# A change to a kernel

A Trainium2 kernel in raw Bass for eight cores. Each change is traced through the code before it is run; then its result is given, and at the end why.

## The inputs

From the reference program:

~~~python
D_MODEL = 1024
BATCH = 8
SEQ = 2048
DEPTH = 2
N_MIXERS = 2
GMLP_CHUNK = 128
GMLP_WIDTH = 2 * D_MODEL
GMLP_GROUPS = 8
GMLP_GROUP_DIM = GMLP_WIDTH // GMLP_GROUPS
N_HEADS = 8
HEAD_DIM = D_MODEL // N_HEADS
MOBA_BLOCK = 256
MOBA_TOPK = 3
MOBA_QCHUNK = 16
ROPE_THETA = 10000.0
D_FF = 2816
CONV_WIDTH = 3
EPS = 1e-6
NEG_INF = -1e30
N_A_LAYERS = (DEPTH + 1) // 2
N_B_LAYERS = DEPTH // 2
def setup_inputs(seed: int = 0) -> dict:
    key = jax.random.key(seed)
    ks = jax.random.split(key, 16)
    f32 = jnp.float32
    nrm = lambda k, shape, s: jax.random.normal(k, shape, f32) * s
    return {
        "x": nrm(ks[0], (BATCH, SEQ, D_MODEL), 1.0),
        "mix_norm": 1.0 + nrm(ks[1], (DEPTH, D_MODEL), 0.05),
        "a_w_in": nrm(ks[2], (N_A_LAYERS, D_MODEL, 2 * GMLP_WIDTH), D_MODEL ** -0.5),
        "a_v_gain": 1.0 + nrm(ks[3], (N_A_LAYERS, GMLP_WIDTH), 0.05),
        "a_w_s": nrm(ks[4], (N_A_LAYERS, GMLP_GROUPS, GMLP_CHUNK, GMLP_CHUNK), GMLP_CHUNK ** -0.5),
        "a_b_s": 1.0 + nrm(ks[5], (N_A_LAYERS, GMLP_GROUPS, GMLP_CHUNK), 0.1),
        "a_w_out": nrm(ks[6], (N_A_LAYERS, GMLP_WIDTH, D_MODEL), GMLP_WIDTH ** -0.5),
        "b_w_qkv": nrm(ks[7], (N_B_LAYERS, D_MODEL, 3 * D_MODEL), D_MODEL ** -0.5),
        "b_w_o": nrm(ks[8], (N_B_LAYERS, D_MODEL, D_MODEL), D_MODEL ** -0.5),
        "ffn_norm": 1.0 + nrm(ks[9], (DEPTH, D_MODEL), 0.05),
        "ffn_w_up": nrm(ks[10], (DEPTH, D_MODEL, 2 * D_FF), D_MODEL ** -0.5),
        "ffn_conv_w": nrm(ks[11], (DEPTH, CONV_WIDTH, 2 * D_FF), CONV_WIDTH ** -0.5),
        "ffn_conv_b": nrm(ks[12], (DEPTH, 2 * D_FF), 0.02),
        "ffn_w_down": nrm(ks[13], (DEPTH, D_FF, D_MODEL), D_FF ** -0.5),
        "final_norm": 1.0 + nrm(ks[14], (D_MODEL,), 0.05),
    }
~~~

## The kernel

This version passes the check below. Parts that the changes do not touch are left out, as marked.

~~~python
import numpy as np
import concourse.bass as bass
import concourse.mybir as mybir
from concourse.bass_utils import run_bass_kernel_spmd
F32 = mybir.dt.float32
BF16 = mybir.dt.bfloat16
I32 = mybir.dt.int32
AF = mybir.ActivationFunctionType
ALU = mybir.AluOpType
AX = mybir.AxisListType
D = 1024
SEQ = 2048
NB = 8
DFF = 2816
EPS = 1e-6
ROPE_THETA = 10000.0
BIG = 3.0e38
SLOTS = 4
C_GAIN = 0
C_VG = 40
C_CW = 56
C_CB = C_CW + 264
C_WS = C_CB + 88
C_BB = C_WS + 1024
NCONST = C_BB + 1024
def slab_defs():
# ... lines 27 to 32 left out
    for dc in range(8):
# ... lines 34 to 40 left out
    for h in range(8):
        d[f"Wqk{h}"] = 8 * 2 * 128
        d[f"Wvh{h}"] = 8 * 128
    for hg in range(2):
        for dh in range(2):
            d[f"Wob{hg}_{dh}"] = 4 * 4 * 128
    return d
def slab_offsets():
    offs = {}
    o = 0
    for k, n in slab_defs().items():
        offs[k] = (o, n)
        o += n
    return offs, o
class Signal:
    def __init__(self, nc, name, steps, by=1):
        self.sem = nc.alloc_semaphore(name)
        self.at = {step: by * (n + 1) for n, step in enumerate(steps)}
        self.last = by * len(self.at)
NORMS = (0, 2, 1, 3, 4)
HALVES = range(2)
TILES = range(4)
CHUNKS = range(8)
HEADS = range(8)
STEPS = [(t, n) for t in TILES for n in range(2 * t + 2)]
NS = len(STEPS)
UNITS = [("k", 0), ("k", 1), ("k", 2), ("k", 3), ("q", 2), ("q", 3), ("q", 0), ("q", 1), ("v", 0), ("v", 1), ("v", 2), ("v", 3)]
AHEAD = 2
def first_col(t, n):
    return 256 if n == 2 * t + 1 else 0
def masked_cols(t, n):
    if t < 2 or n > 2 * t:
        return None
    return (256, 512) if n == 2 * t else (0, 512)
def chunks_in(h, i):
    if h == 7:
        return []
    first = i + sum(STEPS[k][1] == 0 for k in range(i))
    return [first, first + 1] if STEPS[i][1] == 0 else [first]
OUT_IN_LAST = {4: (0, 0, 2), 5: (0, 2, 4), 6: (0, 4, 6), 7: (0, 6, 7), 8: (0, 7, 8),
               9: (1, 0, 2), 10: (1, 2, 4), 11: (1, 4, 5), 12: (1, 5, 6), 13: (1, 6, 7), 14: (1, 7, 8),
               15: (2, 0, 2), 16: (2, 2, 4), 17: (2, 4, 6), 18: (2, 6, 7), 19: (2, 7, 8)}
def extras_in(h, i):
    x = []
    if i == 0 and h == 0:
        x.append(("flip", 0))
    if i == (1 if h == 7 else 0) and h not in (0, 4):
        x.append(("out", h - 1, 3))
    if i == 3:
        x.append(("out", h, 0))
    if i == 8:
        x.append(("out", h, 1))
    if i == (13 if h == 7 else 15):
        x.append(("out", h, 2))
    if h < 7 and i == 13:
        x.append(("gate", h + 1))
    if h < 7 and i == 17:
        x.append(("flip", h + 1))
    if h == 7 and i in OUT_IN_LAST:
        tt, a, b = OUT_IN_LAST[i]
        x += [("wo", 1, tt, dc) for dc in range(a, b)]
    return x
def extras_behind(h):
    if h % 4 != 3:
        return []
    early = [("wo", 0, tt, dc) for tt in range(3) for dc in range(8)] if h == 3 else []
    return early + [("out", h, 3)] + [("wo", h // 4, 3, dc) for dc in range(8)]
def bank_users():
    order = [("unit", 0, u) for u in range(12)] + [("gate", 0)]
    for h in range(8):
        for i in range(NS):
            order += [("unit", h + 1, c // 2) for c in chunks_in(h, i) if c % 2 == 0]
            order += extras_in(h, i)
        order += extras_behind(h)
    bank, before, last = {}, {}, {}
    b = 1
    for user in order:
        b = user[2] % 2 if user[0] == "unit" else 1 - b
        bank[user], before[user], last[b] = b, last.get(b), user
    return bank, before
BANK, BEFORE = bank_users()
def bank_done_before(h, i):
    t, n = STEPS[i]
    if n == 2 * t + 1:
        return h, t, 0
    if n == 0 and t > 0:
        return h, t - 1, 1
    if n == 0 and h > 0:
        return h - 1, 3, 1
    return None
def step_ahead(h, i, by):
    g = h * NS + i + by
    return (g // NS, g % NS) if g < 8 * NS else None
def slab_order():
    seq = []
# ... lines 136 to 139 left out
    def ffn(l):
        for G in range(2):
            yield from (("Wup%d_%d" % (l, G * 11 + j), 0) for j in range(11))
            yield from (("Wd%d_%d_%d" % (l, G, dc), 0) for dc in CHUNKS)
    seq += ffn(0)
    for h in HEADS:
        seq += [("Wqk%d" % h, 0), ("Wvh%d" % h, 0)]
        if h == 4:
# ... lines 148 to 151 left out
def build_nc():
    nc = bass.Bass("TRN2", target_bir_lowering=False)
    offs, WTOT = slab_offsets()
    xT_d = nc.dram_tensor("xT", [8, 128, SEQ], F32, kind="ExternalInput").ap()
    consts_d = nc.dram_tensor("consts", [128, NCONST], F32, kind="ExternalInput").ap()
    wts_d = nc.dram_tensor("wts", [128, WTOT], F32, kind="ExternalInput").ap()
    out_d = nc.dram_tensor("outT", [8, 128, SEQ], F32, kind="ExternalOutput").ap()
    tab_d = nc.dram_tensor("ropetab", [2, 128, SEQ], F32, kind="Internal").ap()
    mask_d = nc.dram_tensor("maskrows", [8, 8, 1024], BF16, kind="Internal").ap()
    SB_LIMIT = 227328
    sb_off = [16512]
    def alloc(name, shape, dt, at=None):
        n = 2 if dt == BF16 else 4
        for s_ in shape[1:]:
            n *= s_
        off = sb_off[0] if at is None else at
        off = (off + 63) // 64 * 64
        assert off + n <= SB_LIMIT, (name, off, n)
        t = nc.alloc_sbuf_tensor_at(name, list(shape), dt, offset=off)
        if at is None:
            sb_off[0] = off + n
        return t
# ... lines 174 to 177 left out
    ident = alloc("ident", [128, 128], BF16)
# ... lines 179 to 183 left out
    ARENA = sb_off[0]
# ... lines 185 to 205 left out
    R = 3
# ... lines 207 to 212 left out
    attnT = alloc("attnT", [128, 4, SEQ], BF16)
# ... lines 214 to 237 left out
    an = alloc("an", [128, 2, 2, 2, 128], BF16, at=late + 4096)
    cm = alloc("cm", [128, 2, 256], BF16, at=wsb_at)
    pair = [nc.alloc_psum_tensor("pair%d" % i, [128, 2, 512], F32) for i in range(2)]
    single = [nc.alloc_psum_tensor("pb%d" % i, [128, 512], F32) for i in range(4, 8)]
# ... lines 242 to 244 left out
    O_STEP = 132
    def sig(name, steps, by=1):
        return Signal(nc, name, steps, by)
    SLABS = slab_order()
    SLAB_AT = {key: i for i, key in enumerate(SLABS)}
    w_landed = [sig("w_landed%d" % s, [i for i in range(len(SLABS)) if i % SLOTS == s], 16) for s in range(SLOTS)]
    def slab(name, turn=0):
        i = SLAB_AT[(name, turn)]
        return wslots[i % SLOTS], w_landed[i % SLOTS].sem, w_landed[i % SLOTS].at[i]
# ... lines 254 to 259 left out
    iota_done = sig("iota_done", ["io_f", "pcol", "tpos", "cm", "blk"])
    setup = sig("setup", ["ident", "ones", "eps", "msk", "wsb", "half", "freq0", "sign"]
                + ["%s%d" % (w, i) for w in ("sin", "cos") for i in range(6)] + ["signed", "cm", "elig", "negb", "ones_v0", "ones_v1"])
    table = sig("table", ["freq", "sin", "cos"])
    sq_act = sig("sq_act", [(g, c) for g in NORMS for c in (0, 2, 4, 6)])
    sq_dve = sig("sq_dve", [(g, c) for g in NORMS for c in (1, 3, 5, 7)])
    stat_mm = sig("stat_mm", [(g, c, tt) for g in NORMS for c in CHUNKS for tt in TILES])
    rs_ln = sig("rs_ln", [(g, tt) for g in NORMS for tt in TILES])
    rs_ok = sig("rs_ok", [(g, tt) for g in NORMS for tt in TILES])
    y_ok = sig("y_ok", [(g, tt, c) for g in NORMS[:-1] for tt in TILES for c in CHUNKS])
    fin_ok = sig("fin_ok", [(c, tt) for c in CHUNKS for tt in TILES])
    VB = [(half, vb, ch) for half in HALVES for vb in range(4) for ch in CHUNKS]
    UT = [(half, fc, tt) for half in HALVES for fc in range(16) for tt in range(2)]
    WO = [(half, dc, tt) for half in HALVES for dc in CHUNKS for tt in range(2)]
# ... lines 274 to 278 left out
    LG = [(l, G) for l in range(2) for G in range(2)]
    UP = [(l, G, n) for l, G in LG for n in range(44)]
    DN = [(l, G, dc, tt) for l, G in LG for dc in CHUNKS for tt in TILES]
# ... lines 282 to 287 left out
    HU = [(h, u) for h in HEADS for u in range(12)]
    RU = [(h, u) for h in HEADS for u in range(8)]
    ST = [(h, i) for h in HEADS for i in range(NS)]
    OB = [(h, t, x) for h in HEADS for t in TILES for x in range(2)]
    OT = [(h, t) for h in HEADS for t in TILES]
    WB = [(hg, tt, dc) for hg in range(2) for tt in TILES for dc in CHUNKS]
    unit_mm = sig("unit_mm", HU)
    r1_ok, rope_ok = sig("r1_ok", RU), sig("rope_ok", RU)
    r2_ok = sig("r2_ok", RU, 2)
    vh_ok = sig("vh_ok", [(h, u) for h in HEADS for u in range(8, 12)])
    km_sum, km_ok, gate_mm, flip_mm, mrow_ok = (sig(n, HEADS) for n in ("km_sum", "km_ok", "gate_mm", "flip_mm", "mrow_ok"))
    gate = sig("gate", [(h, w) for h in HEADS for w in ("gm", "cmp", "rank", "sel", "nm")])
    mask_out = sig("mask_out", HEADS, 16)
    mask_in2, mask_in3 = sig("mask_in2", HEADS, 32), sig("mask_in3", HEADS, 32)
    score_mm, p_exp, pv_mm = sig("score_mm", ST), sig("p_exp", ST), sig("pv_mm", ST)
    p_own = sig("p_own", [(h, i) for h, i in ST if STEPS[i][1] >= 2 * STEPS[i][0]])
    p_sel = sig("p_sel", [(h, i) for h, i in ST if masked_cols(*STEPS[i])])
    rec_ok, an_ok = sig("rec_ok", OB), sig("an_ok", OB)
    turn_mm, at_ok = sig("turn_mm", OT), sig("at_ok", OT)
    wb_mm, wb_add = sig("wb_mm", WB), sig("wb_add", WB)
    slab_done = {}
    for half in HALVES:
        for vb in range(4):
            for kh in range(2):
                slab_done["Wv%d_%d" % (vb, kh), half] = (v_mm, (half, vb, 7))
        for fc in range(16):
            slab_done["Wu%d" % fc, half] = (u_mm, (half, fc, 1))
        for dc in CHUNKS:
            slab_done["Wo%d" % dc, half] = (wo_mm, (half, dc, 1))
    for l, G in LG:
        for j in range(11):
            slab_done["Wup%d_%d" % (l, G * 11 + j), 0] = (up_mm, (l, G, 4 * j + 3, "u"))
        for dc in CHUNKS:
            slab_done["Wd%d_%d_%d" % (l, G, dc), 0] = (dn_mm, (l, G, dc, 3))
    for h in HEADS:
        slab_done["Wqk%d" % h, 0] = (unit_mm, (h, 7))
        slab_done["Wvh%d" % h, 0] = (unit_mm, (h, 11))
    for hg in range(2):
        for dh in range(2):
            slab_done["Wob%d_%d" % (hg, dh), 0] = (wb_mm, (hg, 3, dh * 4 + 3))
    before_norm = {2: wo_add, 1: dn_add, 3: wb_add, 4: dn_add}
    h_done = {2: wo_add.last, 1: dn_add.at[0, 1, 7, 3], 3: wb_add.last, 4: dn_add.last}
    def ts(tt):
        return slice(tt * 512, (tt + 1) * 512)
    def gain(g, c):
        return cst[:, C_GAIN + g * 8 + c:C_GAIN + g * 8 + c + 1]
    def cw(l, chunk, k):
        o = C_CW + (l * 44 + chunk) * 3 + k
        return cst[:, o:o + 1]
    def cb(l, chunk):
        o = C_CB + l * 44 + chunk
        return cst[:, o:o + 1]
    def bank_of(*user):
        return a_bank[BANK[user]]
    scale = float(128 ** -0.5)
    def pe_norm(e, g):
        if g in before_norm:
            e.wait_ge(before_norm[g].sem, h_done[g])
        else:
            e.wait_ge(setup.sem, setup.at["ones"])
        for c in CHUNKS:
            if c % 2 == 0:
                e.wait_ge(sq_act.sem, sq_act.at[g, c])
            else:
                e.wait_ge(sq_dve.sem, sq_dve.at[g, c])
            for tt in TILES:
                e.matmul(pb[tt], lhsT=ones[:, :], rhs=sqb[:, c % 2, ts(tt)], start=c == 0, stop=c == 7).then_inc(stat_mm.sem, 1)
    def pe_gmlp(e):
        for half in HALVES:
            for vb in range(4):
# ... lines 358 to 362 left out
                for ch in CHUNKS:
# ... lines 364 to 371 left out
                    for k in CHUNKS:
                        mm = e.matmul(pb[ch], lhsT=yT[:, k, t0:t0 + 128], rhs=wv[k // 4][:, k % 4, :], start=k == 0, stop=k == 7)
                    mm.then_inc(v_mm.sem, 1)
            for fc in range(16):
                wt, landed, value = slab("Wu%d" % fc, half)
                wu = wt[:, 0:1024].rearrange("p (k c) -> p k c", k=8)
                e.wait_ge(landed, value)
                for tt in range(2):
# ... lines 380 to 384 left out
                    for k in CHUNKS:
                        mm = e.matmul(bu[:, :], lhsT=wu[:, k, :], rhs=yT[:, k, ts(half * 2 + tt)], start=k == 0, stop=k == 7)
                    mm.then_inc(u_mm.sem, 1)
                    if fc >= 2:
                        e.wait_ge(t1_ok.sem, t1_ok.at[half, fc - 2, tt])
# ... lines 390 to 394 left out
                    for c4 in range(4):
                        mm = e.matmul(bs[:, c4 * 128:(c4 + 1) * 128], lhsT=vtm[:, tt * 4 + c4, fc * 128:(fc + 1) * 128],
                                      rhs=wsb[:, fc // 2, :], start=True, stop=True)
                    mm.then_inc(s_mm.sem, 1)
            for dc in CHUNKS:
                wt, landed, value = slab("Wo%d" % dc, half)
                wo = wt[:, 0:2048].rearrange("p (k c) -> p k c", k=16)
                e.wait_ge(landed, value)
                for tt in range(2):
# ... lines 404 to 408 left out
                    for k in range(16):
                        mm = e.matmul(pb[m % 8], lhsT=wo[:, k, :], rhs=uT[:, k, ts(tt)], start=k == 0, stop=k == 15)
                    mm.then_inc(wo_mm.sem, 1)
    def pe_ffn(e, l):
        g = 2 + l
        for G in range(2):
            for j in range(11):
                wt, landed, value = slab("Wup%d_%d" % (l, G * 11 + j))
                wu = wt[:, 0:2048].rearrange("p (k b c) -> p k b c", k=8, b=2)
                e.wait_ge(landed, value)
                for tt in TILES:
                    n = 4 * j + tt
                    if G == 0 and j == 0:
                        e.wait_ge(rs_ln.sem, rs_ln.at[g, 3])
                        e.wait_ge(y_ok.sem, y_ok.at[g, tt, 7])
                    for b, w in enumerate("gu"):
                        bank = (2 * n + b) % 8
                        if n >= 4:
                            e.wait_ge(evac.sem, evac.at[l, G, n - 4, "t" + w])
                        elif G == 1:
                            e.wait_ge(dn_add.sem, dn_add.at[l, 0, 6 + bank // 4, bank % 4])
                        for k in CHUNKS:
                            mm = e.matmul(pb[bank], lhsT=wu[:, k, b, :], rhs=yT[:, k, ts(tt)], start=k == 0, stop=k == 7)
                        mm.then_inc(up_mm.sem, 1)
            for dc in CHUNKS:
                wt, landed, value = slab("Wd%d_%d_%d" % (l, G, dc))
                wd = wt[:, 0:1408].rearrange("p (k c) -> p k c", k=11)
                e.wait_ge(landed, value)
                for tt in TILES:
                    m = 4 * dc + tt
                    if dc == 0:
                        e.wait_ge(act_ok.sem, act_ok.at[l, G, 40 + tt])
                    if dc >= 2:
                        e.wait_ge(dn_add.sem, dn_add.at[l, G, dc - 2, tt])
                    for k in range(11):
                        mm = e.matmul(pb[m % 8], lhsT=wd[:, k, :], rhs=actT[:, k, ts(tt)], start=k == 0, stop=k == 10)
                    mm.then_inc(dn_mm.sem, 1)
    def pe_take(e, *user):
        before = BEFORE[user]
        if before is None:
            return
        what, at = before[0], before[1:]
        if what == "unit" and at[1] < 8:
            e.wait_ge(r1_ok.sem, r1_ok.at[at])
        elif what == "unit":
            e.wait_ge(vh_ok.sem, vh_ok.at[at])
        elif what == "gate":
            e.wait_ge(gate.sem, gate.at[at[0], "gm"])
        elif what == "flip":
            e.wait_ge(mrow_ok.sem, mrow_ok.at[at[0]])
        elif what == "out":
            e.wait_ge(at_ok.sem, at_ok.at[at])
        else:
            e.wait_ge(wb_add.sem, wb_add.at[at])
    def pe_chunk(e, h, c):
        u, half = c // 2, c % 2
        kind, tt = UNITS[u]
        bank = bank_of("unit", h, u)
        if c == 0:
            wt, landed, value = slab("Wqk%d" % h)
            e.wait_ge(landed, value)
        if c == 16:
            wt, landed, value = slab("Wvh%d" % h)
            e.wait_ge(landed, value)
        if half == 0:
            if h == 0 and kind != "v":
                e.wait_ge(rs_ln.sem, rs_ln.at[1, 3])
                e.wait_ge(y_ok.sem, y_ok.at[1, tt, 7])
            pe_take(e, "unit", h, u)
        if kind == "v":
            wvh = slab("Wvh%d" % h)[0][:, 0:1024].rearrange("p (k c) -> p k c", k=8)
            for c4 in range(2 * half, 2 * half + 2):
                tch = tt * 4 + c4
                for k in CHUNKS:
                    mm = e.matmul(bank[:, c4 * 128:(c4 + 1) * 128], lhsT=yT[:, k, tch * 128:(tch + 1) * 128], rhs=wvh[:, k, :],
                                  start=k == 0, stop=k == 7)
        else:
            wqk = slab("Wqk%d" % h)[0][:, 0:2048].rearrange("p (k b c) -> p k b c", k=8, b=2)
            for k in range(4 * half, 4 * half + 4):
                mm = e.matmul(bank[:, :], lhsT=wqk[:, k, "qk".index(kind), :], rhs=yT[:, k, ts(tt)], start=k == 0, stop=k == 7)
        if half == 1:
            mm.then_inc(unit_mm.sem, 1)
    def pe_gate(e, h):
        pe_take(e, "gate", h)
        e.wait_ge(km_ok.sem, km_ok.at[h])
        for a in range(8):
            mm = e.matmul(bank_of("gate", h)[:, a * 8:(a + 1) * 8], lhsT=qT[h % 2][:, (8 + a) * 128:(9 + a) * 128], rhs=kmb[:, :],
                          start=True, stop=True)
        mm.then_inc(gate_mm.sem, 1)
    def pe_flip_mask(e, h):
        pe_take(e, "flip", h)
        e.wait_ge(gate.sem, gate.at[h, "nm"])
        rows = bank_of("flip", h)[0:8, :].bitcast(BF16)
        for a in range(8):
            mm = e.transpose(rows[:, a * 128:(a + 1) * 128], nm[:, a, :], ident[:, :])
        mm.then_inc(flip_mm.sem, 1)
    def pe_turn_out(e, h, t):
        pe_take(e, "out", h, t)
        e.wait_ge(an_ok.sem, an_ok.at[h, t, 1])
        turned = bank_of("out", h, t)[:, :].bitcast(BF16)
        for ql in range(4):
            mm = e.transpose(turned[:, ql * 128:(ql + 1) * 128], an[:, t % 2, ql // 2, ql % 2, :], ident[:, :])
        mm.then_inc(turn_mm.sem, 1)
    def pe_wo(e, hg, tt, dc):
        wt, landed, value = slab("Wob%d_%d" % (hg, dc // 4))
        wo = wt[:, (dc % 4) * 512:(dc % 4 + 1) * 512].rearrange("p (k c) -> p k c", k=4)
        if tt == 0 and dc % 4 == 0:
            e.wait_ge(landed, value)
        if dc == 0:
            e.wait_ge(at_ok.sem, at_ok.at[hg * 4 + 3, tt])
        pe_take(e, "wo", hg, tt, dc)
        for k in range(4):
            mm = e.matmul(bank_of("wo", hg, tt, dc)[:, :], lhsT=wo[:, k, :], rhs=attnT[:, k, ts(tt)], start=k == 0, stop=k == 3)
        mm.then_inc(wb_mm.sem, 1)
    def pe_extra(e, what, *at):
        if what == "gate":
            pe_gate(e, *at)
        elif what == "flip":
            pe_flip_mask(e, *at)
        elif what == "out":
            pe_turn_out(e, *at)
        else:
            pe_wo(e, *at)
    def pe_score(e, h, i):
        t, n = STEPS[i]
        c0, s, g = first_col(t, n), h % 2, h * NS + i
        if i == 0:
            e.wait_ge(rope_ok.sem, rope_ok.at[h, 7])
        if g >= 2:
            e.wait_ge(p_exp.sem, p_exp.at[(g - 2) // NS, (g - 2) % NS])
        for j in range(2):
            kt = 2 * n + j
            mm = e.matmul(pair[g % 2][:, j, c0:512], lhsT=kT[s][:, kt * 128:(kt + 1) * 128],
                          rhs=qT[s][:, t * 512 + c0:(t + 1) * 512], start=True, stop=True)
        mm.then_inc(score_mm.sem, 1)
    def pe_pv(e, h, i):
        t, n = STEPS[i]
        s, p = h % 2, pT[(h * NS + i) % 3]
        if masked_cols(t, n):
            e.wait_ge(p_sel.sem, p_sel.at[h, i])
        elif n >= 2 * t:
            e.wait_ge(p_own.sem, p_own.at[h, i])
        else:
            e.wait_ge(p_exp.sem, p_exp.at[h, i])
        if n == 2 * t:
            e.wait_ge(vh_ok.sem, vh_ok.at[h, 8 + t])
        for x in range(2):
            if n == 0 and h * 4 + t > 0:
                before = h * 4 + t - 1
                e.wait_ge(an_ok.sem, an_ok.at[before // 4, before % 4, x])
            for j in range(2):
                kt = 2 * n + j
                for qi in range(2):
                    ql = 2 * x + qi
                    if kt <= 4 * t + ql:
                        mm = e.matmul(o_bank[x][:, qi * O_STEP:qi * O_STEP + 129], lhsT=p[:, j, ql * 128:(ql + 1) * 128],
                                      rhs=vh[s][:, kt, 0:129], start=kt == 0 and qi == 0, stop=kt == 4 * t + ql, skip_group_check=True)
        mm.then_inc(pv_mm.sem, 1)
    def pe_attn(e):
        for c in range(24):
            pe_chunk(e, 0, c)
        pe_gate(e, 0)
        for i in range(AHEAD):
            pe_score(e, 0, i)
        for h in HEADS:
            for i in range(NS):
                ahead = step_ahead(h, i, AHEAD)
# ... lines 576 to 584 left out
    def act_norm(e, g):
        for c in (0, 2, 4, 6):
# ... lines 587 to 591 left out
            if c >= 2:
                e.wait_ge(stat_mm.sem, stat_mm.at[g, c - 2, 3])
            e.activation(out=sqb[:, 0, :], in_=hT[:, c, :], func=AF.Square).then_inc(sq_act.sem, 1)
        for tt in TILES:
            e.wait_ge(stat_mm.sem, stat_mm.at[g, 7, tt])
            if g == 0 and tt == 0:
                e.wait_ge(setup.sem, setup.at["eps"])
            e.activation(out=rs[:, ts(tt)], in_=pb[tt], func=AF.Ln, scale=1.0 / D, bias=epst[:, :]).then_inc(rs_ln.sem, 1)
            e.wait_ge(rs_ln.sem, rs_ln.at[g, tt])
            e.activation(out=rs[:, ts(tt)], in_=rs[:, ts(tt)], func=AF.Exp, scale=-0.5).then_inc(rs_ok.sem, 1)
    def act_tables(e):
        e.wait_ge(setup.sem, setup.at["sign"])
        e.activation(out=s_pcol[:, 2:3], in_=s_pcol[:, 2:3], func=AF.Exp, scale=-float(np.log(ROPE_THETA)) / 64.0).then_inc(table.sem, 1)
        for w, dst in (("sin", s_sin), ("cos", s_cos)):
            e.wait_ge(setup.sem, setup.at[w + "5"])
            e.activation(out=dst[:, :], in_=dst[:, :], func=AF.Sin).then_inc(table.sem, 1)
    def act_gmlp(e):
        for half in HALVES:
# ... lines 610 to 613 left out
            for vb in range(4):
                for ch in CHUNKS:
                    e.wait_ge(v_mm.sem, v_mm.at[half, vb, ch])
                    v = vtm[:, ch, vb * 512:(vb + 1) * 512]
                    e.activation(out=v, in_=pb[ch], func=AF.Gelu_apprx_tanh).then_inc(v_gelu.sem, 1)
                    e.wait_ge(v_gelu.sem, v_gelu.at[half, vb, ch])
                    e.activation(out=junk[:, :], in_=v, func=AF.Square, accum_out=ssq[:, ch, vb:vb + 1]).then_inc(v_sq.sem, 1)
            e.wait_ge(ss_sum.sem, ss_sum.at[half])
            e.activation(out=rv[:, :], in_=ss[:, :], func=AF.Sqrt, scale=1.0 / 2048, bias=epst[:, :]).then_inc(rv_sqrt.sem, 1)
            for fc in range(16):
                for tt in range(2):
                    e.wait_ge(u_mm.sem, u_mm.at[half, fc, tt])
                    e.activation(out=uT[:, fc, ts(tt)], in_=pb[(4 * fc + 2 * tt) % 8], func=AF.Gelu_apprx_tanh).then_inc(u_gelu.sem, 1)
    def act_ffn(e, l):
        for G in range(2):
            for n in range(44):
                j, tt, i = n // 4, n % 4, (44 * G + n) % R
                jj, c0 = G * 11 + j, 2 + 512 * (n % 4)
                for b, w, a, t, chunk in ((0, "g", ag, tg, jj), (1, "u", au, tu, 22 + jj)):
                    bank = pb[(2 * n + b) % 8]
                    e.wait_ge(up_mm.sem, up_mm.at[l, G, n, w])
                    if n >= 3:
                        e.wait_ge(tap.sem, tap.at[l, G, n - 3, w + "0"])
                    elif G == 1:
                        e.wait_ge(tap.sem, tap.at[l, 0, 43, w + "0"])
                    e.activation(out=a[:, c0:c0 + 512], in_=bank[:, :], func=AF.Copy).then_inc(evac.sem, 1)
                    if n >= 3:
                        e.wait_ge(act_ok.sem, act_ok.at[l, G, n - 3])
                    elif G == 1:
                        e.wait_ge(act_ok.sem, act_ok.at[l, 0, 41 + n])
                    e.activation(out=t[:, i, :], in_=bank[:, :], func=AF.Identity, scale=cw(l, chunk, 2), bias=cb(l, chunk)).then_inc(evac.sem, 1)
                if n > 0:
                    act_gate(e, l, G, n - 1)
            act_gate(e, l, G, 43)
    def act_gate(e, l, G, n):
        i = (44 * G + n) % R
        e.wait_ge(tap.sem, tap.at[l, G, n, "g0"])
        e.activation(out=tg[:, i, :], in_=tg[:, i, :], func=AF.Gelu_apprx_tanh).then_inc(gate_gelu.sem, 1)
    def act_unit(e, h, u):
        kind, tt = UNITS[u]
        if kind == "v":
            e.wait_ge(unit_mm.sem, unit_mm.at[h, u])
            e.activation(out=vh[h % 2][:, tt * 4:(tt + 1) * 4, 0:128], in_=bank_of("unit", h, u)[:, :].rearrange("p (a c) -> p a c", a=4),
                         func=AF.Copy).then_inc(vh_ok.sem, 1)
    def act_exp(e, h, i):
        c0, g = first_col(*STEPS[i]), h * NS + i
        e.wait_ge(score_mm.sem, score_mm.at[h, i])
        if g >= 3:
            e.wait_ge(pv_mm.sem, pv_mm.at[(g - 3) // NS, (g - 3) % NS])
        e.activation(out=pT[g % 3][:, :, c0:512], in_=pair[g % 2][:, :, c0:512], func=AF.Exp, scale=scale).then_inc(p_exp.sem, 1)
    def act_turned(e, h, t):
        e.wait_ge(turn_mm.sem, turn_mm.at[h, t])
        if h == 4:
            e.wait_ge(wb_mm.sem, wb_mm.at[0, t, 7])
        e.activation(out=attnT[:, h % 4, ts(t)], in_=bank_of("out", h, t)[:, :].bitcast(BF16)[:, 0:512], func=AF.Copy).then_inc(at_ok.sem, 1)
    def act_attn(e):
        for u in range(12):
            act_unit(e, 0, u)
        for i in range(AHEAD):
            act_exp(e, 0, i)
        for h in HEADS:
            for i in range(NS):
                ahead = step_ahead(h, i, AHEAD)
                if ahead:
                    act_exp(e, *ahead)
                for c in chunks_in(h, i):
                    if c % 2 == 1:
                        act_unit(e, h + 1, c // 2)
                for extra in extras_in(h, i):
                    if extra[0] == "out":
                        act_turned(e, *extra[1:])
            for extra in extras_behind(h):
                if extra[0] == "out":
                    act_turned(e, *extra[1:])
    def dve_setup(e):
        e.wait_ge(iota_done.sem, iota_done.at["io_f"])
        e.tensor_single_scalar(out=ident[:, :], in_=io_f[:, 0:128], scalar=0.0, op=ALU.is_equal).then_inc(setup.sem, 1)
        e.memset(ones[:, :], 1.0).then_inc(setup.sem, 1)
        e.memset(epst[:, :], EPS).then_inc(setup.sem, 1)
        e.tensor_single_scalar(out=msk[:, :], in_=io_f[:, 0:128], scalar=0.0, op=ALU.is_ge).then_inc(setup.sem, 1)
        e.wait_ge(setup.sem, setup.at["msk"])
        e.wait_ge(cst_in.sem, cst_in.last)
        e.tensor_tensor(out=wsb[:, :, :], in0=cst[:, C_WS:C_WS + 1024].rearrange("p (g t) -> p g t", g=8),
                        in1=msk[:, :].unsqueeze(1).to_broadcast([128, 8, 128]), op=ALU.mult).then_inc(setup.sem, 1)
        e.wait_ge(iota_done.sem, iota_done.at["pcol"])
        e.tensor_single_scalar(out=s_pcol[:, 1:2], in_=s_pcol[:, 0:1], scalar=64.0, op=ALU.is_ge).then_inc(setup.sem, 1)
        e.wait_ge(setup.sem, setup.at["half"])
        e.scalar_tensor_tensor(out=s_pcol[:, 2:3], in0=s_pcol[:, 1:2], scalar=-64.0, in1=s_pcol[:, 0:1], op0=ALU.mult,
                               op1=ALU.add).then_inc(setup.sem, 1)
        e.tensor_scalar(out=s_pcol[:, 3:4], in0=s_pcol[:, 1:2], scalar1=-2.0, scalar2=1.0, op0=ALU.mult, op1=ALU.add).then_inc(setup.sem, 1)
        c1 = 6.28125
        c2 = float(2 * np.pi - c1)
        e.wait_ge(iota_done.sem, iota_done.at["tpos"])
        e.wait_ge(table.sem, table.at["freq"])
        for w, dst, shift in (("sin", s_sin, 0.0), ("cos", s_cos, float(np.pi / 2))):
            e.tensor_scalar(out=dst[:, :], in0=s_tpos[:, :], scalar1=s_pcol[:, 2:3], scalar2=shift, op0=ALU.mult, op1=ALU.add).then_inc(setup.sem, 1)
            e.wait_ge(setup.sem, setup.at[w + "0"])
            e.tensor_scalar(out=s_ktmp[:, :], in0=dst[:, :], scalar1=float(1.0 / (2 * np.pi)), scalar2=None, op0=ALU.mult).then_inc(setup.sem, 1)
            e.wait_ge(setup.sem, setup.at[w + "1"])
            e.tensor_copy(out=s_kf[:, :], in_=s_ktmp[:, :]).then_inc(setup.sem, 1)
            e.wait_ge(setup.sem, setup.at[w + "2"])
            e.scalar_tensor_tensor(out=dst[:, :], in0=s_kf[:, :], scalar=-c1, in1=dst[:, :], op0=ALU.mult, op1=ALU.add).then_inc(setup.sem, 1)
            e.wait_ge(setup.sem, setup.at[w + "3"])
            e.scalar_tensor_tensor(out=dst[:, :], in0=s_kf[:, :], scalar=-c2, in1=dst[:, :], op0=ALU.mult, op1=ALU.add).then_inc(setup.sem, 1)
            e.wait_ge(setup.sem, setup.at[w + "4"])
            e.tensor_scalar(out=dst[:, :], in0=dst[:, :], scalar1=-3.1415925, scalar2=3.1415925, op0=ALU.max, op1=ALU.min).then_inc(setup.sem, 1)
        e.wait_ge(table.sem, table.at["sin"])
        e.tensor_scalar(out=s_sin[:, :], in0=s_sin[:, :], scalar1=s_pcol[:, 3:4], scalar2=None, op0=ALU.mult).then_inc(setup.sem, 1)
    def dve_norm(e, g):
        for c in (1, 3, 5, 7):
            if g in before_norm:
                if c == 1:
                    e.wait_ge(before_norm[g].sem, h_done[g])
            else:
                e.wait_ge(x_in[c].sem, x_in[c].last)
            if c >= 3:
# ... lines 730 to 739 left out
        for tt in TILES:
# ... lines 741 to 744 left out
    def dve_gmlp(e):
        for half in HALVES:
# ... lines 747 to 756 left out
            for fc in range(16):
                gr = fc // 2
                for tt in range(2):
# ... lines 760 to 770 left out
                    e.wait_ge(u_gelu.sem, u_gelu.at[half, fc, tt])
                    e.tensor_tensor(out=uT[:, fc, ts(tt)], in0=t1[:, i, :], in1=uT[:, fc, ts(tt)], op=ALU.mult).then_inc(us_ok.sem, 1)
            for dc in CHUNKS:
                for tt in range(2):
# ... lines 775 to 777 left out
    def dve_ffn(e, l):
# ... lines 779 to 781 left out
        for G in range(2):
# ... lines 783 to 796 left out
            for dc in CHUNKS:
                for tt in TILES:
                    e.wait_ge(dn_mm.sem, dn_mm.at[l, G, dc, tt])
                    e.tensor_tensor(out=hT[:, dc, ts(tt)], in0=pb[(4 * dc + tt) % 8], in1=hT[:, dc, ts(tt)], op=ALU.add).then_inc(dn_add.sem, 1)
    def dve_gate(e, l, G, n):
        i = (44 * G + n) % R
        e.wait_ge(gate_gelu.sem, gate_gelu.at[l, G, n])
        e.wait_ge(tap.sem, tap.at[l, G, n, "u0"])
        e.tensor_tensor(out=actT[:, n // 4, ts(n % 4)], in0=tg[:, i, :], in1=tu[:, i, :], op=ALU.mult).then_inc(act_ok.sem, 1)
    def dve_attn_consts(e):
        e.wait_ge(iota_done.sem, iota_done.at["blk"])
        e.tensor_scalar(out=cm[:, :, :], in0=kf[:, 0:512].rearrange("p (j i) -> p j i", j=2), scalar1=0.0, scalar2=BIG,
                        op0=ALU.is_ge, op1=ALU.mult).then_inc(setup.sem, 1)
        e.tensor_single_scalar(out=elig[:, :, :], in_=kf[:, 512:576].rearrange("p (a b) -> p a b", a=8), scalar=0.0,
                               op=ALU.is_ge).then_inc(setup.sem, 1)
        e.wait_ge(setup.sem, setup.at["elig"])
        e.tensor_scalar(out=negb[:, :, :], in0=elig[:, :, :], scalar1=-1.0, scalar2=1e30, op0=ALU.add, op1=ALU.mult).then_inc(setup.sem, 1)
        for s in range(2):
            e.memset(vh[s][:, :, 128:130], 1.0).then_inc(setup.sem, 1)
    def dve_rope(e, h, u):
        k, cols = h * 8 + u, ts(UNITS[u][1])
        e.wait_ge(unit_mm.sem, unit_mm.at[h, u])
        if k == 0:
            e.wait_ge(cos_in.sem, cos_in.last)
            e.wait_ge(sin_in.sem, sin_in.last)
        if k >= 2:
            e.wait_ge(rope_ok.sem, rope_ok.at[(k - 2) // 8, (k - 2) % 8])
        e.tensor_tensor(out=r2[0:64, k % 2, :], in0=bank_of("unit", h, u)[64:128, :], in1=sinT[64:128, cols], op=ALU.mult).then_inc(r2_ok.sem, 1)
        e.tensor_tensor(out=r2[64:128, k % 2, :], in0=bank_of("unit", h, u)[0:64, :], in1=sinT[0:64, cols], op=ALU.mult).then_inc(r2_ok.sem, 1)
        e.tensor_tensor(out=r1[:, k % 2, :], in0=bank_of("unit", h, u)[:, :], in1=cosT[:, cols], op=ALU.mult).then_inc(r1_ok.sem, 1)
    def dve_unit(e, h, u):
        if u < 8:
            dve_rope(e, h, u)
        if u == 5:
            e.wait_ge(rope_ok.sem, rope_ok.at[h, 3])
            e.reduce_sum(out=km32[:, :], in_=kT[h % 2][:, :].rearrange("p (n t) -> p n t", n=8), axis=AX.X).then_inc(km_sum.sem, 1)
            e.wait_ge(km_sum.sem, km_sum.at[h])
            e.tensor_scalar(out=kmb[:, :], in0=km32[:, :], scalar1=1.0 / 256, scalar2=None, op0=ALU.mult).then_inc(km_ok.sem, 1)
    def dve_gates(e, h):
        e.wait_ge(gate_mm.sem, gate_mm.at[h])
        if h == 0:
            e.wait_ge(setup.sem, setup.at["negb"])
        e.tensor_tensor(out=gm[:, :, :], in0=bank_of("gate", h)[:, 0:64].rearrange("p (a b) -> p a b", a=8), in1=negb[:, :, :],
                        op=ALU.add).then_inc(gate.sem, 1)
        e.wait_ge(gate.sem, gate.at[h, "gm"])
# ... lines 842 to 850 left out
    def dve_mask_rows(e, h):
        e.wait_ge(flip_mm.sem, flip_mm.at[h])
        if h > 0:
            e.wait_ge(mask_out.sem, mask_out.at[h - 1])
        e.tensor_copy(out=mrow[:, :], in_=bank_of("flip", h)[0:8, :].bitcast(BF16)).then_inc(mrow_ok.sem, 1)
    def dve_masks(e, h, i):
        t, n = STEPS[i]
# ... lines 858 to 862 left out
        if masked_cols(t, n):
            a, b = masked_cols(t, n)
            if n == 0:
                mask_in = mask_in2 if t == 2 else mask_in3
                e.wait_ge(mask_in.sem, mask_in.at[h])
            if n == 2 * t:
                rows = (mrep2d if t == 2 else mrep3d)[:, :]
            else:
                rows = (mrep2 if t == 2 else mrep3)[:, n, :]
            e.wait_ge(p_exp.sem, p_exp.at[h, i])
            e.tensor_tensor(out=p[:, :, a:b], in0=p[:, :, a:b], in1=rows.unsqueeze(1).to_broadcast([128, 2, b - a]),
                            op=ALU.min).then_inc(p_sel.sem, 1)
    def dve_normalize(e, h, t, x):
        last = STEPS.index((t, 2 * t + x))
        e.wait_ge(pv_mm.sem, pv_mm.at[h, last])
        tiles = o_bank[x][:, 0:2 * O_STEP].rearrange("p (a c) -> p a c", a=2)
        n = h * 4 + t
        if n > 0:
            e.wait_ge(an_ok.sem, an_ok.at[(n - 1) // 4, (n - 1) % 4, x])
        if n > 1:
            e.wait_ge(turn_mm.sem, turn_mm.at[(n - 2) // 4, (n - 2) % 4])
        e.reciprocal(out=rec[:, x, :], in_=tiles[:, :, 128]).then_inc(rec_ok.sem, 1)
        e.wait_ge(rec_ok.sem, rec_ok.at[h, t, x])
        e.tensor_tensor(out=an[:, t % 2, x, :, :], in0=tiles[:, :, 0:128], in1=rec[:, x, :].unsqueeze(2).to_broadcast([128, 2, 128]),
                        op=ALU.mult).then_inc(an_ok.sem, 1)
    def dve_wo(e, hg, tt, dc):
        e.wait_ge(wb_mm.sem, wb_mm.at[hg, tt, dc])
        if hg == 1:
            e.wait_ge(wb_add.sem, wb_add.at[0, tt, dc])
        e.tensor_tensor(out=hT[:, dc, ts(tt)], in0=bank_of("wo", hg, tt, dc)[:, :], in1=hT[:, dc, ts(tt)], op=ALU.add).then_inc(wb_add.sem, 1)
    def dve_extra(e, what, *at):
        if what == "gate":
            dve_gates(e, *at)
        elif what == "flip":
            dve_mask_rows(e, *at)
        elif what == "wo":
            dve_wo(e, *at)
    def dve_attn(e):
        for u in range(12):
            dve_unit(e, 0, u)
        dve_gates(e, 0)
        dve_masks(e, 0, 0)
        for h in HEADS:
            for i in range(NS):
                done = bank_done_before(h, i)
                if done and not (h == 4 and i == 0):
                    dve_normalize(e, *done)
                after = step_ahead(h, i, 1)
                if after:
                    dve_masks(e, *after)
                for c in chunks_in(h, i):
                    if c % 2 == 1:
                        dve_unit(e, h + 1, c // 2)
                for extra in extras_in(h, i):
                    dve_extra(e, *extra)
            if h % 4 == 3:
                dve_normalize(e, h, 3, 1)
            for extra in extras_behind(h):
                dve_extra(e, *extra)
    def pool_program(e):
        issued = [0]
        def load_through(key, ahead=SLOTS - 1):
            while issued[0] < min(SLAB_AT[key] + 1 + ahead, len(SLABS)):
                i = issued[0]
                name = SLABS[i][0]
                o, ne = offs[name]
                if i >= SLOTS:
                    done, step = slab_done[SLABS[i - SLOTS]]
                    e.wait_ge(done.sem, done.at[step])
                e.dma_start(out=wslots[i % SLOTS][:, 0:ne], in_=wts_d[:, o:o + ne]).then_inc(w_landed[i % SLOTS].sem, 16)
                issued[0] += 1
        load_through(("Wv0_0", 0))
        e.iota(io_f[:, :], pattern=[[1, 256]], base=0, channel_multiplier=-1, allow_small_or_imprecise_dtypes=True).then_inc(iota_done.sem, 1)
        e.iota(s_pcol[:, 0:1], pattern=[[0, 1]], base=0, channel_multiplier=1, allow_small_or_imprecise_dtypes=True).then_inc(iota_done.sem, 1)
        e.iota(s_tpos[:, :], pattern=[[1, SEQ]], base=0, channel_multiplier=0, allow_small_or_imprecise_dtypes=True).then_inc(iota_done.sem, 1)
        load_through(("Wd0_1_7", 0))
        e.wait_ge(dn_add.sem, h_done[1])
        e.iota(kf[:, 0:512].rearrange("p (j i) -> p j i", j=2), pattern=[[-128, 2], [1, 256]], base=0, channel_multiplier=-1,
               allow_small_or_imprecise_dtypes=True).then_inc(iota_done.sem, 1)
        e.iota(kf[:, 512:576].rearrange("p (a b) -> p a b", a=8), pattern=[[1, 8], [-2, 8]], base=6, channel_multiplier=0,
               allow_small_or_imprecise_dtypes=True).then_inc(iota_done.sem, 1)
        for h in HEADS:
            load_through(("Wqk%d" % h, 0))
            for u in range(8):
# ... lines 947 to 950 left out
                e.wait_ge(r1_ok.sem, r1_ok.at[h, u])
                e.wait_ge(r2_ok.sem, r2_ok.at[h, u])
                e.tensor_tensor(out=(qT if kind == "q" else kT)[h % 2][:, ts(tt)], in0=r1[:, k % 2, :], in1=r2[:, k % 2, :],
                                op=ALU.add).then_inc(rope_ok.sem, 1)
            load_through(("Wvh%d" % h, 0))
        load_through(("Wd1_1_7", 0))
    def sp_program(e):
        e.dma_start(out=cst[:, :], in_=consts_d).then_inc(cst_in.sem, 16)
        for c in CHUNKS:
            e.dma_start(out=hT[:, c, :], in_=xT_d[c]).then_inc(x_in[c].sem, 16)
        e.wait_ge(setup.sem, setup.at["signed"])
        e.dma_start(out=tab_d[0], in_=s_sin[:, :]).then_inc(tab_out.sem, 16)
        e.wait_ge(table.sem, table.at["cos"])
        e.dma_start(out=tab_d[1], in_=s_cos[:, :]).then_inc(tab_out.sem, 16)
        e.wait_ge(tab_out.sem, tab_out.last)
        e.wait_ge(dn_add.sem, h_done[1])
        e.dma_start(out=sinT[:, :], in_=tab_d[0]).then_inc(sin_in.sem, 16)
        e.dma_start(out=cosT[:, :], in_=tab_d[1]).then_inc(cos_in.sem, 16)
        for h in HEADS:
            e.wait_ge(mrow_ok.sem, mrow_ok.at[h])
            e.dma_start(out=mask_d[h], in_=mrow[:, :]).then_inc(mask_out.sem, 16)
            e.wait_ge(mask_out.sem, mask_out.at[h])
            if h > 0:
                e.wait_ge(p_sel.sem, p_sel.at[h - 1, STEPS.index((2, 4))])
            e.dma_start(out=mrep2[:, :, :], in_=mask_d[h][0:4, 0:512].partition_broadcast(128)).then_inc(mask_in2.sem, 16)
            e.dma_start(out=mrep2d[:, :], in_=mask_d[h][4, 256:512].partition_broadcast(128)).then_inc(mask_in2.sem, 16)
            if h > 0:
                e.wait_ge(p_sel.sem, p_sel.at[h - 1, STEPS.index((3, 6))])
            e.dma_start(out=mrep3[:, :, :], in_=mask_d[h][0:6, 512:1024].partition_broadcast(128)).then_inc(mask_in3.sem, 16)
            e.dma_start(out=mrep3d[:, :], in_=mask_d[h][6, 768:1024].partition_broadcast(128)).then_inc(mask_in3.sem, 16)
        for c in CHUNKS:
            e.wait_ge(fin_ok.sem, fin_ok.at[c, 3])
            e.dma_start(out=out_d[c], in_=hT[:, c, :]).then_inc(out_done.sem, 16)
        e.wait_ge(out_done.sem, out_done.last)
    with nc.Block() as block:
        @block.tensor
        def _(e):
            pe_norm(e, 0)
            pe_gmlp(e)
            pe_norm(e, 2)
            pe_ffn(e, 0)
            pe_norm(e, 1)
            pe_attn(e)
            pe_norm(e, 3)
            pe_ffn(e, 1)
            pe_norm(e, 4)
        @block.scalar
        def _(e):
            act_tables(e)
            act_norm(e, 0)
            act_gmlp(e)
            act_norm(e, 2)
            act_ffn(e, 0)
            act_norm(e, 1)
            act_attn(e)
            act_norm(e, 3)
            act_ffn(e, 1)
            act_norm(e, 4)
        @block.vector
        def _(e):
            dve_setup(e)
            dve_norm(e, 0)
            dve_gmlp(e)
            dve_norm(e, 2)
            dve_ffn(e, 0)
            dve_attn_consts(e)
            dve_norm(e, 1)
            dve_attn(e)
            dve_norm(e, 3)
            dve_ffn(e, 1)
            dve_norm(e, 4)
        @block.gpsimd
        def _(e):
            pool_program(e)
        @block.sync
        def _(e):
            sp_program(e)
    return nc
def _kpc(w, nk):
    C = w.shape[1]
    return np.ascontiguousarray(w.reshape(nk, 128, C).transpose(1, 0, 2))
# ... lines 1032 to 1034 left out
    def put(name, arr):
        o, n = offs[name]
        wts[:, o:o + n] = arr.reshape(128, n)
# ... lines 1038 to 1045 left out
    for dc in range(8):
# ... lines 1047 to 1065 left out
    for hg in range(2):
# ... lines 1067 to 1102 left out
~~~

## The check

Each version is built for the chip and then run in the instruction-level simulator with its race detector on. The run must end, and the outputs must be finite and agree with the reference within bounds. A version can fail by a data race, a semaphore race, a deadlock, NaN or inf, wrong values, a read of memory that it has not written, or a refusal by the build. The simulator fills memory that was never written with NaN and refuses most reads of bytes that still belong to an earlier tile.

## Change 1, to the kernel above

~~~diff
--- before.py
+++ after.py
@@ -84,14 +84,6 @@
     x = []
     if i == 0 and h == 0:
         x.append(("flip", 0))
-    if i == (1 if h == 7 else 0) and h not in (0, 4):
-        x.append(("out", h - 1, 3))
-    if i == 3:
-        x.append(("out", h, 0))
-    if i == 8:
-        x.append(("out", h, 1))
-    if i == (13 if h == 7 else 15):
-        x.append(("out", h, 2))
     if h < 7 and i == 13:
         x.append(("gate", h + 1))
     if h < 7 and i == 17:
@@ -104,7 +96,7 @@
     if h % 4 != 3:
         return []
     early = [("wo", 0, tt, dc) for tt in range(3) for dc in range(8)] if h == 3 else []
-    return early + [("out", h, 3)] + [("wo", h // 4, 3, dc) for dc in range(8)]
+    return early + [("wo", h // 4, 3, dc) for dc in range(8)]
 def bank_users():
     order = [("unit", 0, u) for u in range(12)] + [("gate", 0)]
     for h in range(8):
@@ -303,7 +295,7 @@
     p_own = sig("p_own", [(h, i) for h, i in ST if STEPS[i][1] >= 2 * STEPS[i][0]])
     p_sel = sig("p_sel", [(h, i) for h, i in ST if masked_cols(*STEPS[i])])
     rec_ok, an_ok = sig("rec_ok", OB), sig("an_ok", OB)
-    turn_mm, at_ok = sig("turn_mm", OT), sig("at_ok", OT)
+    at_ok = sig("at_ok", OT, 64)
     wb_mm, wb_add = sig("wb_mm", WB), sig("wb_add", WB)
     slab_done = {}
     for half in HALVES:
@@ -456,8 +448,6 @@
             e.wait_ge(gate.sem, gate.at[at[0], "gm"])
         elif what == "flip":
             e.wait_ge(mrow_ok.sem, mrow_ok.at[at[0]])
-        elif what == "out":
-            e.wait_ge(at_ok.sem, at_ok.at[at])
         else:
             e.wait_ge(wb_add.sem, wb_add.at[at])
     def pe_chunk(e, h, c):
@@ -502,13 +492,6 @@
         for a in range(8):
             mm = e.transpose(rows[:, a * 128:(a + 1) * 128], nm[:, a, :], ident[:, :])
         mm.then_inc(flip_mm.sem, 1)
-    def pe_turn_out(e, h, t):
-        pe_take(e, "out", h, t)
-        e.wait_ge(an_ok.sem, an_ok.at[h, t, 1])
-        turned = bank_of("out", h, t)[:, :].bitcast(BF16)
-        for ql in range(4):
-            mm = e.transpose(turned[:, ql * 128:(ql + 1) * 128], an[:, t % 2, ql // 2, ql % 2, :], ident[:, :])
-        mm.then_inc(turn_mm.sem, 1)
     def pe_wo(e, hg, tt, dc):
         wt, landed, value = slab("Wob%d_%d" % (hg, dc // 4))
         wo = wt[:, (dc % 4) * 512:(dc % 4 + 1) * 512].rearrange("p (k c) -> p k c", k=4)
@@ -525,8 +508,6 @@
             pe_gate(e, *at)
         elif what == "flip":
             pe_flip_mask(e, *at)
-        elif what == "out":
-            pe_turn_out(e, *at)
         else:
             pe_wo(e, *at)
     def pe_score(e, h, i):
@@ -661,11 +642,6 @@
         if g >= 3:
             e.wait_ge(pv_mm.sem, pv_mm.at[(g - 3) // NS, (g - 3) % NS])
         e.activation(out=pT[g % 3][:, :, c0:512], in_=pair[g % 2][:, :, c0:512], func=AF.Exp, scale=scale).then_inc(p_exp.sem, 1)
-    def act_turned(e, h, t):
-        e.wait_ge(turn_mm.sem, turn_mm.at[h, t])
-        if h == 4:
-            e.wait_ge(wb_mm.sem, wb_mm.at[0, t, 7])
-        e.activation(out=attnT[:, h % 4, ts(t)], in_=bank_of("out", h, t)[:, :].bitcast(BF16)[:, 0:512], func=AF.Copy).then_inc(at_ok.sem, 1)
     def act_attn(e):
         for u in range(12):
             act_unit(e, 0, u)
@@ -679,12 +655,6 @@
                 for c in chunks_in(h, i):
                     if c % 2 == 1:
                         act_unit(e, h + 1, c // 2)
-                for extra in extras_in(h, i):
-                    if extra[0] == "out":
-                        act_turned(e, *extra[1:])
-            for extra in extras_behind(h):
-                if extra[0] == "out":
-                    act_turned(e, *extra[1:])
     def dve_setup(e):
         e.wait_ge(iota_done.sem, iota_done.at["io_f"])
         e.tensor_single_scalar(out=ident[:, :], in_=io_f[:, 0:128], scalar=0.0, op=ALU.is_equal).then_inc(setup.sem, 1)
@@ -880,7 +850,7 @@
         if n > 0:
             e.wait_ge(an_ok.sem, an_ok.at[(n - 1) // 4, (n - 1) % 4, x])
         if n > 1:
-            e.wait_ge(turn_mm.sem, turn_mm.at[(n - 2) // 4, (n - 2) % 4])
+            e.wait_ge(at_ok.sem, at_ok.at[(n - 2) // 4, (n - 2) % 4])
         e.reciprocal(out=rec[:, x, :], in_=tiles[:, :, 128]).then_inc(rec_ok.sem, 1)
         e.wait_ge(rec_ok.sem, rec_ok.at[h, t, x])
         e.tensor_tensor(out=an[:, t % 2, x, :, :], in0=tiles[:, :, 0:128], in1=rec[:, x, :].unsqueeze(2).to_broadcast([128, 2, 128]),
@@ -966,6 +936,13 @@
         e.wait_ge(dn_add.sem, h_done[1])
         e.dma_start(out=sinT[:, :], in_=tab_d[0]).then_inc(sin_in.sem, 16)
         e.dma_start(out=cosT[:, :], in_=tab_d[1]).then_inc(cos_in.sem, 16)
+        def turn_out(h, t):
+            if h == 4:
+                e.wait_ge(wb_mm.sem, wb_mm.at[0, t, 7])
+            for ql in range(4):
+                e.wait_ge(an_ok.sem, an_ok.at[h, t, ql // 2])
+                e.dma_start(out=attnT[:, h % 4, t * 512 + ql * 128:t * 512 + (ql + 1) * 128], in_=an[:, t % 2, ql // 2, ql % 2, :],
+                            transpose=True).then_inc(at_ok.sem, 16)
         for h in HEADS:
             e.wait_ge(mrow_ok.sem, mrow_ok.at[h])
             e.dma_start(out=mask_d[h], in_=mrow[:, :]).then_inc(mask_out.sem, 16)
@@ -978,6 +955,11 @@
                 e.wait_ge(p_sel.sem, p_sel.at[h - 1, STEPS.index((3, 6))])
             e.dma_start(out=mrep3[:, :, :], in_=mask_d[h][0:6, 512:1024].partition_broadcast(128)).then_inc(mask_in3.sem, 16)
             e.dma_start(out=mrep3d[:, :], in_=mask_d[h][6, 768:1024].partition_broadcast(128)).then_inc(mask_in3.sem, 16)
+            if h > 0:
+                turn_out(h - 1, 3)
+            for t in range(3):
+                turn_out(h, t)
+        turn_out(7, 3)
         for c in CHUNKS:
             e.wait_ge(fin_ok.sem, fin_ok.at[c, 3])
             e.dma_start(out=out_d[c], in_=hT[:, c, :]).then_inc(out_done.sem, 16)
~~~

### Trace

1. The diff, hunk by hunk.
 - `extras_in`: the four `("out", ...)` entries go. "flip", "gate" and "wo" stay.
 - `extras_behind`: the "out" of tile 3 goes, so `BANK` and `BEFORE` are recomputed.
 - Signals: `turn_mm` goes. `at_ok = sig("at_ok", OT, 64)` now has values 64, 128, ..., 2048.
 - `pe_take`, `pe_turn_out`, `pe_extra`: the PE transposes of `an` and their branches go.
 - `act_turned` and its two loops in `act_attn` go.
 - `dve_normalize`: the wait before overwriting `an` moves from `turn_mm` to `at_ok`, index n-2.
 - `sp_program`: `turn_out` issues four DMA transposes from `an` to `attnT`, 16 each on `at_ok`. It is called for tile 3 of the previous head, then tiles 0 to 2 of this head, and (7, 3) at the end.

2. Bank schedule. Do two users now share a bank wrongly, or wait on one that is unfinished? Start: unit (0,11) takes bank 1 and gate 0 takes bank 0. At (0,0), unit (1,0) takes bank 0 after "gm", and flip 0 takes bank 1 after `vh_ok` of unit 11. At i=13 chunk 17 ends unit 8 (bank 0), so the gate takes bank 1, whose last user is unit 7 (`r1_ok`). At i=14 unit 9 takes bank 1 after "gm", which DVE produces in its extras of i=13. At i=17 chunk 21 ends unit 10, the flip takes bank 1 after unit 9, and unit 11 follows at i=18 after `mrow_ok`. Behind head 3 the 32 "wo" users alternate 0, 1, ..., each waiting on `wb_add` two back. Every kind left in `BEFORE` has a branch in `pe_take`. Most of the `pe_attn` loop is left out; it dispatches through `pe_extra`, and its unseen lines are not judged.

3. Is the DMA transpose legal? Source `an[:, t % 2, x, qi, :]` is [128, 128] BF16 in SBUF; the destination is 128 columns of `attnT`, also SBUF. The Trainium skill's DMA page asks for HWDGE, a 2-byte dtype, a partition count that is a multiple of 16 and 32-byte alignment. `e` is sync. Column starts are multiples of 256 bytes, and `alloc` rounds bases to 64. Both offsets fit. All transposes come from SP, so there is one transposing stream; ordinary SP and Pool loads beside it need nothing.

4. Values. PE wrote `turned[d, ql*128 + q] = an[q, d]` and ACT copied 512 columns into `ts(t)`. The DMA writes the same 128 by 128 block at `t * 512 + ql * 128`. The index `ql // 2, ql % 2` is unchanged, so the result agrees.

5. Can SP deadlock? STEPS has t=0 at 0-1, t=1 at 2-5, t=2 at 6-11, t=3 at 12-19. Head 0: `mrow_ok[0]` comes in DVE's extras of (0,0). SP then loads the masks and waits on `an_ok[0,0,*]`, produced at i=1 and i=2. Tile 1 comes at 5 and 6, tile 2 at 11 and 12. SP then waits `mrow_ok[1]` at i=17. `p_sel[0, step 18]` is made by `dve_masks` at i=17 before that flip, so it does not block.
 Tile 3's x=1 is normalized at (h+1, 0), and its DMA is issued after the new masks. DVE first needs `at_ok[h,3]` at (h+1, 5), which is later.
 Head 3: its last normalize is at the head's end; `turn_out(3,3)` sits in SP's head-4 turn, whose `mrow_ok[4]` came at (3,17). PE's "wo" for tt=3 can therefore be met. Head 4 waits `wb_mm.at[0, t, 7]`, which PE reaches behind head 3. Head 7: wo (1,0,0) at i=4 needs tile 0, normalized by i=2; tt=1 at 9 follows i=6; tt=2 at 15 follows i=12. No cycle in the printed lines.

6. Is `attnT` overwritten early? Rows of head group 0 are read by `pe_wo`, and `turn_out(4, t)` waits for the last of that tile. Heads 5 to 7 follow on SP after the wait on `wb_mm.at[0, 3, 7]`. Closed by that line.

7. Does `an` reach the DMA complete? `an_ok.at[h, t, ql // 2]` precedes each start. It is one engine's increment per half, in OB order, so the read after write is closed.

8. Now the semaphore itself. Four DMAs give 64 per tile, so a wait at 64*(n+1) is sound if only tiles up to n can have raised it. Does anything keep tile n+1's DMAs back until tile n has landed?
 SP issues tile 1's transposes after `an_ok[0,1,0]` and `an_ok[0,1,1]`. DVE writes those at i=5 and i=6 with n=1, and `if n > 1` is not entered, so no `at_ok` wait stands before them. SP itself never waits on `at_ok`. So up to eight transposes, tiles 0 and 1, are in flight on one semaphore.
 DVE's wait for (0,2,0) at i=11 is `at_ok >= 64`. It wants tile 0's four. Three of tile 0 (48) plus one of tile 1 (16) also make 64, as do partial engine counts.

9. Does queue order rescue it? All eight are on the SP queue. The Trainium skill's DMA page says completion is not FIFO per issuing engine, and that two DMAs in flight sharing a semaphore let the earlier wait pass on the later DMA's increments. It asks for one semaphore per in-flight slot. Issue order on SP therefore gives nothing.

10. A middle trip, n=12, tile (3,0): `an_ok` of n=13 needs `at_ok` of n=11 only, so tiles 12 and 13 can be in flight together. PE's `pe_wo` for tt=0 waits `at_ok >= 832`; that can be met with part of tile 12 missing, leaving its read of `attnT` unordered with the DMA write. Likewise normalize n=14 may overwrite `an[:, 0]` under tile 12's read. At the last trip `at_ok.at[7,3]` = 2048 is the total, and only that one is unambiguous.

11. Contrast with the kept signals. `mask_in2` puts two DMAs on one semaphore, but the next head's pair is issued only after `p_sel[h-1]`, which follows the wait on the earlier value. `w_landed` is per slot, with `slab_done` before reuse. `x_in` is per chunk. `at_ok` has no such gate.

12. Weighing. Layout, legality, values, banks and SP order close. The fault is the shared count on `at_ok`: first at DVE's wait for 64 before (0,2,0), then at each interior wait. It exists by structure, although the real timing probably has tile 0 landed long before. The forecast is that the detector reports a semaphore wait that different DMAs' increments can meet; the unordered `an` and `attnT` accesses are its consequence. A pass would need the detector to take transposes on one queue as finishing in order.

Verdict before the run: it fails with a semaphore race (chance of passing: 22 in 100).

### Result

The version failed with a semaphore race.

~~~text
SemaphoreRace: DVE (I-16186) waits for semaphore $171 at_ok >= 64, which can be met by SP (I-19108) (incremented it to 16), SP (I-19110) (incremented it to 32), SP (I-19112) (incremented it to 48), SP (I-19114) (incremented it to 64) and also by SP (I-19116) (incremented it to 80), SP (I-19118) (incremented it to 96), SP (I-19120) (incremented it to 112), SP (I-19122) (incremented it to 128): on hardware the wait may pass after either.
~~~

## Trying a fix

Step 8 found this fault. DVE's `at_ok >= 64` before tile (0,2,0) wants SP's first four increments (16 to 64), but tile 1's four (80 to 128) can supply it. SP must not issue a tile's transposes before the previous tile's have landed; one wait in `turn_out` cures every interior wait.

~~~diff
--- before.py
+++ after.py
@@ -938,4 +938,7 @@
         e.dma_start(out=cosT[:, :], in_=tab_d[1]).then_inc(cos_in.sem, 16)
         def turn_out(h, t):
+            n = h * 4 + t
+            if n > 0:
+                e.wait_ge(at_ok.sem, at_ok.at[(n - 1) // 4, (n - 1) % 4])
             if h == 4:
                 e.wait_ge(wb_mm.sem, wb_mm.at[0, t, 7])
~~~

Tile n's four DMAs now start only after `at_ok` holds all 64*n of the earlier tiles, so any later increment is ordered behind those a wait counts, for DVE and for `pe_wo` alike. SP waits only on DMAs it has already issued, so no cycle is added. The largest count stays 2048. What remains is a second fault behind the first: an ordering lost with `act_turned` in left-out lines. Chance of passing: 86 in 100.

The patched version passed the check.

The pass confirms that ordering each tile's transposes behind the previous tile's removes the race; the patched version was not run on a chip. It cures the fault and keeps the DMA transposes, but gives up the overlap of two tiles' transposes on SP. A few of the 31 waits, such as tile (4,0)'s on 1024, repeat an order that DVE already kept. No other printed place shows the slip.

## Why change 1 failed

The deciding rule is the Trainium skill's page on DMA: completion is not FIFO per issuing engine, and DMAs in flight that share a semaphore can satisfy an earlier wait. Before the change, PE's `turn_mm` and ACT's `at_ok` rose by one per instruction. By that page a chip could be harmed too: `an` could be overwritten while a transpose still reads it. That damage was not run.

The trace in hindsight. The forecast was right, by the real cause. Step 8 decided it, with step 9 giving the queue rule.

Step 2, "each waiting on `wb_add` two back": the first two of the 32 wait on `vh_ok` of units (4, 10) and (4, 11).

Step 10, "only that one is unambiguous", and step 12, "at each interior wait": 1024, 1856, 1920 and 1984 are unambiguous too. DVE's `dve_wo` follows PE's wait on each, and DVE normalizes the next tile only afterwards; for 1856, at i=4 against i=5. The wait for 1792 cannot pass early either: only DVE waits for it, at n = 29, which comes after the `dve_wo` that followed PE's wait for 1856.

Step 9 asks for one semaphore per in-flight slot. The patched version keeps one semaphore and passes, because only one tile's transposes are in flight on it at a time.

Steps 2 and 5 leaned on a partly unseen `pe_attn`. The patched version's pass supports the layout, values and SP order of steps 3 to 6 in the simulator.

To carry over. When per-instruction signals are replaced by DMA completions on one semaphore, check for each interior wait whether a later DMA can start both before that wait has passed and before the DMAs it counts are known to have landed; if so, its increments can meet that wait, unless the waiting engine already knows by then that the counted DMAs have landed.
